# A change to a kernel

A Trainium2 kernel in raw Bass. Each change is traced through the code before it is run; then its result is given, and at the end why.

## The inputs

From the reference program:

~~~python
D_MODEL = 1024
BATCH = 1
SEQ = 512
DEPTH = 1
DEC_BATCH = 8
DEC_SEQ = 1
PAST_LEN = 1024
PAGE_SIZE = 128
LRU_WIDTH = D_MODEL // 2
LRU_BLOCKS = 8
LRU_BLOCK = LRU_WIDTH // LRU_BLOCKS
CONV_WIDTH = 4
LRU_C = 8.0
N_HEADS = 8
N_KV_HEADS = 2
HEAD_DIM = 64
Q_PER_KV = N_HEADS // N_KV_HEADS
ATTN_WIDTH = N_HEADS * HEAD_DIM
KV_WIDTH = N_KV_HEADS * HEAD_DIM
WINDOW = 128
BLOCK = 128
MIX_WIDTH = LRU_WIDTH + ATTN_WIDTH
IN_WIDTH = 2 * LRU_WIDTH + ATTN_WIDTH + 2 * KV_WIDTH
SPLITS = (LRU_WIDTH, 2 * LRU_WIDTH, 2 * LRU_WIDTH + ATTN_WIDTH, 2 * LRU_WIDTH + ATTN_WIDTH + KV_WIDTH)
N_GROUPS = 4
EXPERTS_PER_GROUP = 8
N_EXPERTS = N_GROUPS * EXPERTS_PER_GROUP
TOP_K = 2
D_EXPERT = D_MODEL // 4
DEEPNORM_ALPHA = (2.0 * DEPTH) ** 0.25
DEEPNORM_BETA = (8.0 * DEPTH) ** -0.25
LN_EPS = 1e-5
RMS_EPS = 1e-6
kernel_name = 'hymba_rglru_swa_sink_hier_moe_deepnorm_step'
~~~

The reference program's inputs, by name, type and shape:

~~~text
x_prompt: float32 [1, 512, 1024]
x_sample: float32 [8, 1, 1024]
c_prompt: float32 [1, 1024]
c_sample: float32 [8, 1024]
state_conv: float32 [1, 8, 3, 512]
state_h: float32 [1, 8, 512]
cache_k: float32 [1, 8, 128, 2, 64]
cache_v: float32 [1, 8, 128, 2, 64]
w_ada: float32 [1, 1024, 6144]
b_ada: float32 [1, 6144]
w_in: float32 [1, 1024, 1792]
conv_w: float32 [1, 4, 512]
conv_b: float32 [1, 512]
w_rg_a: float32 [1, 8, 64, 64]
b_rg_a: float32 [1, 8, 64]
w_rg_x: float32 [1, 8, 64, 64]
b_rg_x: float32 [1, 8, 64]
lru_lambda: float32 [1, 512]
sinks: float32 [1, 8]
g_lru: float32 [1, 512]
g_attn: float32 [1, 512]
w_out: float32 [1, 1024, 1024]
ln1_g: float32 [1, 1024]
ln1_b: float32 [1, 1024]
w_group: float32 [1, 1024, 4]
b_group: float32 [1, 4]
w_router: float32 [1, 4, 1024, 8]
b_router: float32 [1, 4, 8]
w_gate: float32 [1, 32, 1024, 256]
w_up: float32 [1, 32, 1024, 256]
w_down: float32 [1, 32, 256, 1024]
ln2_g: float32 [1, 1024]
ln2_b: float32 [1, 1024]
~~~

## The kernel

This version passes the check below. Parts that the changes do not touch are left out, as marked.

~~~python
import concourse.bass as bass
from concourse import mybir
from contextlib import ExitStack
F32 = mybir.dt.float32
BF16 = mybir.dt.bfloat16
I32 = mybir.dt.int32
U32 = mybir.dt.uint32
ALU = mybir.AluOpType
ACT = mybir.ActivationFunctionType
AX = mybir.AxisListType
P = 128
D = 1024
KD = D // P
T = 512
NS = 8
NT = T + NS
TT = T // P
HALF = 256
NC = NS + 1
W = 512
FW = W // P
# ... lines 22 to 27 left out
NG, EPG, NE = 4, 8, 32
DE = 256
CAP = 64
NPAIR = NE // 2
MAXSTEP = (2 * NT + (CAP - 1) * NPAIR) // CAP
RING = 4
AHEAD = RING - 1
TURNS = (MAXSTEP + RING - 1) // RING
MINTURNS = NPAIR // RING
NSTEP = RING * TURNS + RING
# ... lines 38 to 43 left out
CONV = T + CW - 1 + NS * CW
XC = CONV - (CW - 1)
S0 = T + CW - 1
XH = XC // 2
def build(nc, A, O):
# ... lines 49 to 55 stand in the diff
            here += v
        small_at = [here]
        def place(name, shape, off, dt=F32):
            return nc.alloc_sbuf_tensor_at(name, shape, dt, offset=off)
        def row(name, shape, region, off, dt=F32):
            return place(name, shape, at[region] + off, dt)
        def small(name, shape, dt=F32):
# ... lines 63 to 66 left out
            t = place(name, shape, small_at[0], dt)
# ... lines 68 to 71 left out
        def late(name, shape, dt=F32):
            n = 4
            for d in shape[1:]:
                n *= d
            t = row(name, shape, "w", late_at[0], dt)
            late_at[0] += (n + 31) // 32 * 32
            assert late_at[0] <= size["w"]
            return t
        x_tok = row("x_tok", [P, TT + 1, D], "x", 0)
# ... lines 81 to 109 left out
        tails = row("tails", [20, FW, P], "m", 18048)
        mod = row("mod", [P, 5, D], "m", 0)
        sq = row("sq", [P, 2 * FW, NT], "h", 0)
        smod = row("smod", [NS, 4, D], "h", 0)
        ada = row("ada", [P, 4, 2048], "r", 0)
        win = row("win", [P, 3, KD, 256], "r", 32768)
        crow = row("crow", [NC, D], "r", 57344)
        csil = row("csil", [NC, D], "r", 61440)
        fill = row("fill", [P, 2 * NSTEP], "r", 65536, I32)
        prm = row("prm", [40, P], "r", 66784)
        stt_in = row("stt_in", [32, W], "r", 67296)
        b_row = row("b_row", [P, 3, 512], "y", 4 * NT * 4)
        cT = row("cT", [P, KD, 32], "r", 96448)
        mT = row("mT", [P, 2, KD, NC], "r", 97472)
        qT = row("qT", [P, FW, NT], "r", 71744)
        kTz = row("kTz", [P, NKV, 2, T], "r", 57344)
        vtok = row("vtok", [P, TT, P], "r", 65536)
        kvT = row("kvT", [P, 2, NT], "r", 67584)
        PT = row("PT", [P, 2, NKV, G * P], "r", 80064)
        Pm = [row("P0", [P, NH, 2 * P], "r", 88256), row("P1", [P, NH, 2 * P], "h", 4 * NT * 4)]
        u = row("u", [P, 2, D], "r", 73728)
        h2 = row("h2", [P, 2, D], "r", 81920)
        h2T = row("h2T", [P, KD, NT], "r", 49152)
        wr = row("wr", [P, KD, NG + NE], "r", 94208)
        LGT = row("LGT", [NG + NE, NT], "r", 90112)
        rs = row("rs", [P, 264], "r", 96448)
# ... lines 136 to 142 stand in the diff
        ident = small("ident", [P, P])
        mask = small("mask", [P, 2, P])
# ... lines 145 to 147 left out
        iota_e = small("iota_e", [P, NE])
        iota_i = small("iota_i", [P, NE], I32)
        pair_id = small("pair_id", [P, TT + 1, 2, 2], I32)
# ... lines 151 to 165 left out
        brt = small("brt", [NG + NE, 1])
# ... lines 167 to 169 left out
        hot = small("hot", [P, TT + 1, NE], BF16)
        wt = small("wt", [P, TT + 1, 2])
        oh = small("oh", [P, TT + 1, 2, NE])
        rank = small("rank", [P, TT + 1, 2])
        slot = small("slot", [P, TT + 1, 2], U32)
        pmax = late("pmax", [P, NPAIR])
        pnum_i = late("pnum_i", [P, 2, NPAIR], I32)
        pnum = late("pnum", [P, NPAIR])
        pend = late("pend", [P, NPAIR])
        pend_i = late("pend_i", [P, NPAIR], I32)
        pbase = late("pbase", [P, NPAIR, 2])
        base_of = late("base_of", [P, TT + 1, 2])
        sgrid_i = row("sgrid_i", [P, NSTEP, NPAIR], "y", 0, I32)
        sgrid = row("sgrid", [P, NSTEP, NPAIR], "y", 4096)
        past = row("past", [P, NSTEP, NPAIR], "y", 8192)
        ohb = row("ohb", [P, (TT + 1) * 2, NE], "y", 10496)
        LG = row("LG", [P, TT + 1, NG + NE], "y", 11776)
        le = row("le", [P, TT + 1, NE], "y", 12512)
        cand = row("cand", [P, TT + 1, NE], "y", 13152)
        eq = row("eq", [P, TT + 1, NE], "y", 13792)
        gt = row("gt", [P, 4, TT + 1, NG], "y", 14432)
# ... lines 191 to 197 stand in the diff
        idx_all = late("idx_all", [P, NSTEP, 2], I32)
        gidx = late("gidx", [P, RING], I32)
        sidx = late("sidx", [P, RING], I32)
        mark = small("mark", [P, 1])
# ... lines 202 to 207 stand in the diff
            return ctx.enter_context(nc.semaphore(name))
        c_in, x_in, small_in, kv_in, brow_in, wrg_in = (sem(n) for n in ("c_in", "x_in", "small_in", "kv_in", "brow_in", "wrg_in"))
        ada_in = [sem(f"ada_in{i}") for i in range(4)]
# ... lines 211 to 217 stand in the diff
        small_ps, small_ready = sem("small_ps"), sem("small_ready")
        ada_used, m_ready, m_stored = sem("ada_used"), sem("m_ready"), sem("m_stored")
        mT_ps, mT_ready = sem("mT_ps"), sem("mT_ready")
        h_v, h_a = sem("h_v"), sem("h_a")
        win_ps, zin_ready = sem("win_ps"), sem("zin_ready")
        xc_ready, gate_ps, gate_tanh, decay_ready = sem("xc_ready"), sem("gate_ps"), sem("gate_tanh"), sem("decay_ready")
# ... lines 224 to 230 stand in the diff
        S_ps, S_masked, nb_ready, exp_done, rden_ready, P_ready, Pv_ready = (sem(n) for n in (
            "S_ps", "S_masked", "nb_ready", "exp_done", "rden_ready", "P_ready", "Pv_ready"))
        PT_ps, PT_ready, O_ps, O_stored = (sem(n) for n in ("PT_ps", "PT_ready", "O_ps", "O_stored"))
        sq_ready, ss_sum_ps, ms_ready, rs_ready, rT_ready = (sem(n) for n in (
            "sq_ready", "ss_sum_ps", "ms_ready", "rs_ready", "rT_ready"))
        yg_ready, L_ps, A_ps, L_ready, A_used = (sem(n) for n in (
# ... lines 237 to 243 stand in the diff
            "top_ready", "top_exp", "hot_ready", "rank_ps", "mod2_ready", "slot_ready"))
        tab_init, tab_done, count_ps, steps_ready, grid_ready = (sem(n) for n in (
            "tab_init", "tab_done", "count_ps", "steps_ready", "grid_ready"))
        idx_in, idx_ready = sem("idx_in"), sem("idx_ready")
        X_in = [sem(f"X_in{j}") for j in range(RING)]
        XT_ps, XT_v, XT_a, gu_ps, silu_done, z_ready, zT_ps, zT_ready, y_ps, y_v, y_a = (sem(n) for n in (
            "XT_ps", "XT_v", "XT_a", "gu_ps", "silu_done", "z_ready", "zT_ps", "zT_ready", "y_ps", "y_v", "y_a"))
        y_out = [sem(f"y_out{j}") for j in range(RING)]
        experts_done, yy_in, out_ready, out_done = sem("experts_done"), [sem(f"yy_in{i}") for i in range(TT + 1)], sem("out_ready"), [sem("out_done0"), sem("out_done1")]
        f_used, xhat2_ready = sem("f_used"), sem("xhat2_ready")
        state_done, cache_done = sem("state_done"), sem("cache_done")
        dve_step, act_step, pool_step = sem("dve_step"), sem("act_step"), sem("pool_step")
# ... lines 256 to 258 left out
        HALVES = [(0, HALF), (HALF, NT - HALF)]
        TILES = [(t, P) for t in range(TT)] + [(TT, NS)]
# ... lines 261 to 263 left out
        wg_d = A["w_gate"][0].rearrange("e (p k) f -> e p k f", k=KD)
        wu_d = A["w_up"][0].rearrange("e (p k) f -> e p k f", k=KD)
        wd_d = A["w_down"][0].rearrange("e (p k) d -> e p k d", k=2)
        @block.sync
        def _(sp):
            sp.dma_start(crow[0:NS, :], A["c_sample"][:, :]).then_inc(c_in, 16)
            sp.dma_start(crow[NS:NC, :], A["c_prompt"][:, :]).then_inc(c_in, 16)
            sp.dma_start(x_tok[:, 0:TT, :], A["x_prompt"][0].rearrange("(t p) d -> p t d", p=P)).then_inc(x_in, 16)
            sp.dma_start(x_tok[0:NS, TT, :], A["x_sample"].rearrange("b s d -> (b s) d")).then_inc(x_in, 16)
# ... lines 273 to 277 left out
            wi = pair_rows(A["w_in"][0])
            for n, c in enumerate(WCH):
                if n >= 3:
                    sp.wait_ge(win_ps, 4 * (n - 2))
# ... lines 282 to 291 stand in the diff
                for g in range(4):
                    c0 = r * 2048 + g * 512
                    sp.dma_start(md[:, c0:c0 + 512], m_sb[32 * g:32 * g + NC, r, :]).then_inc(m_stored, 16)
# ... lines 295 to 302 stand in the diff
            for n, i in enumerate((2, 4, 3)):
                sp.dma_start(mod[:, n, :], m_dram[NS:NC, i, :].broadcast_to((P, D))).then_inc(mod_in, 16)
# ... lines 305 to 311 stand in the diff
            for g in range(NG):
                sp.dma_start(wr[:, :, NG + g * EPG:NG + (g + 1) * EPG], pair_rows(A["w_router"][0, g])).then_inc(wr_in, 16)
# ... lines 314 to 348 stand in the diff
                    sp.dma_start(yy[0:n, t, c, :], y_dram[c * NT + t * P:c * NT + t * P + n, :]).then_inc(yy_in[t], 16)
            yp = O[0][0].rearrange("(t p) d -> t p d", p=P)
            for t, n in TILES:
# ... lines 352 to 357 left out
        def _(pool):
            steps = [0]
            def link(ins):
                steps[0] += 1
                ins.then_inc(pool_step, 1)
                pool.wait_ge(pool_step, steps[0])
            def step(ins):
                steps[0] += 1
                ins.then_inc(pool_step, 1)
# ... lines 367 to 396 left out
            for j in range(4):
                pool.dma_start(b_row[32 * j:32 * j + NC, :, :],
                               A["b_ada"].rearrange("a (r j n) -> a r j n", r=3, j=4)[:, :, j, :].broadcast_to((NC, 3, 512))).then_inc(brow_in, 16)
            for g, a in enumerate(("w_rg_a", "w_rg_x")):
# ... lines 401 to 404 left out
            for j in range(KD, 3 * KD):
                pool.wait_ge(ada_used, j - 3)
                pool.dma_start(ada[:, j % 4, :], wa[:, j % KD, (j // KD) * 2048:(j // KD + 1) * 2048]).then_inc(ada2_in[j % 4], 16)
                if j == 2 * KD:
                    pool.wait_ge(tab_init, 16)
# ... lines 410 to 416 stand in the diff
            pool.dma_start(O[3][0], rows_[11:12, :]).then_inc(state_done, 16)
            pool.dma_start(O[7][0], rows_[12:20, :]).then_inc(state_done, 16)
            pool.wait_ge(vt_ready, 3)
# ... lines 420 to 427 left out
                    pool.tensor_scalar(Pm[b % 2][:, h, keys], Pm[b % 2][:, h, keys], rden[:, b % 2, h:h + 1], None,
                                       ALU.mult).then_inc(P_ready, 1)
# ... lines 430 to 436 stand in the diff
            pool.wait_ge(tab_init, 16)
            for t, n in TILES:
                pool.wait_ge(xhat_ready, t + 1)
                link(pool.tensor_tensor(x_tok[0:n, t, :], u[0:n, t % 2, :], mod[0:n, 3, :], ALU.mult))
                pool.tensor_tensor(x_tok[0:n, t, :], x_tok[0:n, t, :], mod[0:n, 4, :], ALU.add).then_inc(x1_ready, 1)
# ... lines 442 to 444 left out
            link(pool.iota(sgrid_i[:, :, :], pattern=[[1, NSTEP], [0, NPAIR]], base=0, channel_multiplier=0))
            pool.tensor_copy(sgrid[:, :, :], sgrid_i[:, :, :]).then_inc(grid_ready, 1)
            pool.wait_ge(slot_ready, 1)
            for t, n in TILES:
                for c in range(2):
                    pool.indirect_dma_start(table[:, :], bass.IndirectOffsetOnAxis(ap=slot[0:n, t, c:c + 1], axis=0),
                                            pair_id[0:n, t, c, :], None, bounds_check=2 * NSTEP * CAP - 1,
                                            oob_is_err=False).then_inc(tab_done, 16)
            pool.wait_ge(tab_done, 16 * 2 * (TT + 1))
            pool.wait_ge(h2_stored[0], 16 * (TT // 2 + 1))
            pool.wait_ge(h2_stored[1], 16 * (TT // 2))
            for h in range(2):
                pool.dma_start(idx_all[CAP * h:CAP * h + CAP, :, :],
                               table[NSTEP * CAP * h:NSTEP * CAP * (h + 1), :].rearrange("(s j) w -> j s w", j=CAP)).then_inc(idx_in, 16)
# ... lines 459 to 463 left out
            def gather(j, s, n):
                pool.tensor_copy(gidx[:, j:j + 1], idx_all[:, bass.ds(s, 1), 0]).then_inc(idx_ready, 1)
                pool.wait_ge(idx_ready, counted(n + 1))
                pool.indirect_dma_start(X[:, j, :], None, h_dram[:, :],
                                        bass.IndirectOffsetOnAxis(ap=gidx[:, j:j + 1], axis=0),
                                        bounds_check=NT - 1, oob_is_err=False).then_inc(X_in[j], 16)
            def scatter(j, s):
# ... lines 471 to 473 left out
                pool.tensor_copy(sidx[:, j:j + 1], idx_all[:, bass.ds(s, 1), 1]).then_inc(idx_ready, 1)
# ... lines 475 to 500 left out
            for t, n in TILES:
# ... lines 502 to 504 left out
                pool.tensor_tensor(yout[0:n, t % 2, :], ff[0:n, t % 2, :], mod[0:n, 4, :], ALU.add).then_inc(out_ready, 1)
        @block.scalar
        def _(act):
            steps = [0]
            def link(ins):
                steps[0] += 1
                ins.then_inc(act_step, 1)
                act.wait_ge(act_step, steps[0])
# ... lines 513 to 519 left out
            act.dma_start(sinks8[:, 0, :], A["sinks"].broadcast_to((P, NH))).then_inc(small_in, 16)
# ... lines 521 to 525 left out
            act.dma_start(brt[0:NG, :], A["b_group"].rearrange("a g -> g a")).then_inc(kv_in, 16)
            act.dma_start(brt[NG:NG + NE, :], A["b_router"][0].rearrange("g (e a) -> (g e) a", a=1)).then_inc(kv_in, 16)
# ... lines 528 to 533 left out
            for k in range(1, KD, 2):
                act.wait_ge(xT_ps, k + 1)
                act.activation(hT[:, k, 0:T], B[k % 4][:, :], ACT.Copy).then_inc(xT_a, 1)
# ... lines 537 to 540 left out
            for k in range(1, KD, 2):
                act.activation(hT[:, k, 0:T], hT[:, k, 0:T], ACT.Identity, scale=mT[:, 1, k, NS:NC],
                               bias=mT[:, 0, k, NS:NC]).then_inc(h_a, 1)
# ... lines 544 to 556 left out
            for q, f in enumerate(ORDER):
                b0 = (q % 2) * 2
                if q < FW:
# ... lines 560 to 564 left out
                    act.activation(xb[:, q % 2, CW - 1 + HALF:CW - 1 + T], B[b0 + 1][:, 0:T - HALF], ACT.Copy).then_inc(zin_ready, 1)
                    act.activation(xb[:, q % 2, S0 + CW - 1:CONV:CW], B[b0 + 1][:, T - HALF:NT - HALF], ACT.Copy).then_inc(zin_ready, 1)
# ... lines 567 to 632 left out
            def mixer_out(t, n):
                act.wait_ge(L_ps, t + 1)
                if t >= 2:
                    act.wait_ge(x1_ready, t - 1)
# ... lines 637 to 645 left out
            def copy_h2T(t, n):
                act.wait_ge(h2T_ps, 2 * t + 2)
                act.activation(h2T[:, 4:8, t * P:t * P + n], B[5][:, :].rearrange("p (k m) -> p k m", m=P)[:, :, 0:n], ACT.Copy).then_inc(h2T_a, 1)
# ... lines 649 to 662 left out
            def turn(i, peeled):
                for j in range(RING):
                    n = RING * i + j
                    act.wait_ge(gu_ps, n + 1)
                    act.activation(silu_g[:, :], B[2 + j % 2][:, 0:DE], ACT.Silu).then_inc(silu_done, 1)
# ... lines 668 to 670 left out
                    act.wait_ge(y_ps, n + 1)
                    if not peeled:
                        act.wait_ge(y_out[j], 16 * i)
                    act.activation(yo[:, j, 512:D], B[6][:, :], ACT.Copy).then_inc(y_a, 1)
# ... lines 675 to 692 left out
        def _(dve):
            steps = [0]
            def link(ins):
                steps[0] += 1
                ins.then_inc(dve_step, 1)
                dve.wait_ge(dve_step, steps[0])
            def step(ins):
                steps[0] += 1
                ins.then_inc(dve_step, 1)
# ... lines 702 to 705 left out
            dve.tensor_copy(cT[:, :, 0:NC], B[7][:, 0:KD * 16].rearrange("p (k c) -> p k c", c=16)[:, :, 0:NC]).then_inc(cT_ready, 1)
            for k in range(0, KD, 2):
                dve.wait_ge(xT_ps, k + 1)
                dve.tensor_copy(hT[:, k, 0:T], B[k % 4][:, :]).then_inc(xT_v, 1)
            dve.wait_ge(xs_ps, 1)
            dve.tensor_copy(hT[:, :, T:NT], B[6][:, 0:KD * NS].rearrange("p (k b) -> p k b", b=NS)).then_inc(xT_v, 1)
# ... lines 712 to 758 left out
            for k in range(0, KD, 2):
                dve.tensor_scalar(hT[:, k, 0:T], hT[:, k, 0:T], mT[:, 1, k, NS:NC], mT[:, 0, k, NS:NC], ALU.mult, ALU.add).then_inc(h_v, 1)
            link(dve.tensor_tensor(hT[:, :, T:NT], hT[:, :, T:NT], mT[:, 1, :, 0:NS], ALU.mult))
            dve.tensor_tensor(hT[:, :, T:NT], hT[:, :, T:NT], mT[:, 0, :, 0:NS], ALU.add).then_inc(h_v, 1)
# ... lines 763 to 782 left out
            def lru(f):
# ... lines 784 to 792 left out
                link(dve.tensor_tensor_scan(yT[:, f, 0:T], aa[:, 0:T], ti[:, 0:T], 0.0, ALU.mult, ALU.add))
                link(dve.tensor_tensor(yT[:, f, T:NT], aa[:, S0:XC:CW], stT[:, f, 24:32], ALU.mult))
                link(dve.tensor_tensor(yT[:, f, T:NT], yT[:, f, T:NT], ti[:, S0:XC:CW], ALU.add))
                dve.tensor_copy(tail_in[:, f, 11:20], yT[:, f, T - 1:NT]).then_inc(lru_done, 1)
# ... lines 797 to 806 left out
                dve.tensor_tensor(yT[:, f, :], yT[:, f, :], gel[:, f, :], ALU.mult).then_inc(ylru, 1)
            dve.wait_ge(vt_ps, 1)
# ... lines 809 to 816 stand in the diff
                for half in range(2):
                    dve.tensor_copy(qz[64 * kv:64 * kv + 64, :, kv * G + half:(kv + 1) * G:2].rearrange("p b i -> p i b"),
                                    qT[64 * half:64 * half + 64, 2 * kv:2 * kv + 2, T:NT]).then_inc(qz_ready, 1)
            dve.wait_ge(kv_ready, 2)
            dve.tensor_copy(kbT[:, :, WIN:WIN + 1], kvT[:, 0, T:NT].rearrange("p (b a) -> p b a", a=1)).then_inc(qz_ready, 1)
# ... lines 822 to 926 left out
            def modulate2(t, n):
                scale = mod[:, 1, :] if t < TT else smod[0:NS, 1, :]
                shift = mod[:, 2, :] if t < TT else smod[0:NS, 2, :]
                dve.wait_ge(xhat_ready, t + 1)
                if t >= 2:
                    dve.wait_ge(h2_stored[t % 2], 16 * (t // 2))
# ... lines 933 to 935 left out
            def copy_h2T(t, n):
                dve.wait_ge(h2T_ps, 2 * t + 1)
                dve.tensor_copy(h2T[:, 0:4, t * P:t * P + n], B[4][:, :].rearrange("p (k m) -> p k m", m=P)[:, :, 0:n]).then_inc(h2T_v, 1)
            dve.wait_ge(mod2_ready, 1)
            for i in range(TT + 2):
                if i == TT:
                    dve.wait_ge(mod2_ready, 2)
                if i <= TT:
                    residual(*TILES[i])
                if i >= 1:
                    copy_h2T(*TILES[i - 1])
# ... lines 947 to 955 stand in the diff
                return iota_e[:, 0:n].rearrange("p (a n) -> p a n", a=1).broadcast_to((P, TT + 1, n))
            def first_of(value, best, n, out):
# ... lines 958 to 964 left out
            step(dve.tensor_copy(LG[:, 0:TT, :], B[6][:, 0:TT * (NG + NE)].rearrange("p (t e) -> p t e", e=NG + NE)))
            step(dve.tensor_copy(LG[0:NS, TT, :], B[6][0:NS, TT * (NG + NE):(TT + 1) * (NG + NE)]))
            settle()
            link(dve.tensor_reduce(col[:, 0, :], LG[:, :, 0:NG], AX.X, ALU.max))
            dve.tensor_tensor(gt[:, 0, :, :], LG[:, :, 0:NG], per_tile(col[:, 0, :], NG), ALU.subtract).then_inc(top_ready, 1)
            first_of(LG[:, :, 0:NG], col[:, 0, :], NG, gt[:, 2, :, :])
            link(dve.tensor_scalar(gt[:, 3, :, :], gt[:, 2, :, :], 1.0, -NEG, ALU.subtract, ALU.mult))
            for e in range(EPG):
                step(dve.tensor_tensor(le[:, :, e::EPG], LG[:, :, NG + e::EPG], gt[:, 3, :, :], ALU.add))
            settle()
            link(dve.tensor_reduce(col[:, 1, :], le[:, :, :], AX.X, ALU.max))
            first_of(le[:, :, :], col[:, 1, :], NE, oh[:, :, 0, :])
# ... lines 977 to 986 left out
            link(dve.tensor_tensor_scan(pend[:, :], ones[:, 0:NPAIR], pnum[:, :], 0.0, ALU.mult, ALU.add))
            step(dve.tensor_copy(pend_i[:, :], pend[:, :]))
            link(dve.tensor_tensor(pmax[:, :], pend[:, :], pnum[:, :], ALU.subtract))
            for h in range(2):
                step(dve.tensor_scalar(pbase[:, :, h], pmax[:, :], float(CAP), float(h * NSTEP * CAP), ALU.mult, ALU.add))
            settle()
            link(dve.tensor_tensor(ohb[:, :, :], oh[:, :, :, :].rearrange("p t c e -> p (t c) e"),
                                   pbase[:, :, :].rearrange("p (a n) h -> p a (n h)", a=1).broadcast_to((P, (TT + 1) * 2, NE)), ALU.mult))
            link(dve.tensor_reduce(base_of[:, :, :].rearrange("p t c -> p (t c)"), ohb[:, :, :], AX.X, ALU.add))
            dve.wait_ge(rank_ps, 1)
            for c in range(2):
                step(dve.tensor_tensor(rk[:, c::2, :], oh[:, :, c, :], B[7][:, 0:(TT + 1) * NE].rearrange("p (t e) -> p t e", e=NE), ALU.mult))
# ... lines 999 to 1006 left out
            dve.wait_ge(grid_ready, 1)
# ... lines 1008 to 1015 stand in the diff
            dve.wait_ge(steps_ready, 1)
# ... lines 1017 to 1019 left out
            def turn(i, peeled):
                for j in range(RING):
# ... lines 1022 to 1025 left out
                    dve.tensor_tensor(z[:, :], silu_g[:, :], B[2 + j % 2][:, DE:2 * DE], ALU.mult).then_inc(z_ready, 1)
                    copy_XT(j + 1, n + 1)
                    dve.wait_ge(y_ps, n + 1)
# ... lines 1029 to 1033 left out
            with dve.Fori(1, MINTURNS) as i:
                turn(i, False)
            nturns = dve.value_load(turns[0:1, 0:1], min_val=MINTURNS, max_val=TURNS)
# ... lines 1037 to 1043 stand in the diff
                f = yy[0:n, t, 0, :]
                link(dve.scalar_tensor_tensor(out=f, in0=yy[0:n, t, 1, :], scalar=wt[0:n, t, 1:2], in1=f, op0=ALU.mult, op1=ALU.add))
                link(dve.tensor_tensor(f, f, gate, ALU.mult))
                link(dve.scalar_tensor_tensor(out=f, in0=x_tok[0:n, t, :], scalar=ALPHA, in1=f, op0=ALU.mult, op1=ALU.add))
# ... lines 1048 to 1052 left out
                dve.tensor_tensor(ff[0:n, t % 2, :], f, mod[0:n, 3, :], ALU.mult).then_inc(xhat2_ready, 1)
        @block.tensor
        def _(pe):
            pe.wait_ge(consts, 1)
            pe.wait_ge(csil_ready, 1)
            for k in range(KD):
                last = pe.transpose(B[7][:, 16 * k:16 * k + NC], csil[:, k::KD], ident[0:NC, 0:NC])
# ... lines 1060 to 1149 left out
            pe.transpose(B[5][:, 0:P], kvT[:, 0, T - P:T], ident[:, :])
            for n in range(2):
                last = pe.transpose(B[5][0:NS, (1 + n) * P:(2 + n) * P], kvT[:, n, T:NT], ident[:, :])
            last.then_inc(vt_ps, 1)
            pe.wait_ge(lru_done, FW)
# ... lines 1155 to 1166 stand in the diff
            pe.wait_ge(kcT_ready, 2)
            pe.wait_ge(qz_ready, 5)
# ... lines 1169 to 1237 left out
            def project_out(t, n):
# ... lines 1239 to 1250 left out
                else:
                    pe.wait_ge(L_ready, 2 * t)
                    for f in range(FW):
                        for g in range(2):
                            for c in range(2):
                                j = 2 * g + c
                                last = pe.matmul(B[0][32 * j:32 * j + n, :], yT[:, FW * g + f, T:NT],
                                                 wout[:, FW * g + f, c * 512:(c + 1) * 512], start=(f == 0), stop=(f == FW - 1))
                    last.then_inc(L_ps, 1)
            def transpose_h2(t, n):
                pe.wait_ge(h2_ready, t + 1)
                if t == 0:
                    pe.wait_ge(rT_ready, 3)
                else:
                    pe.wait_ge(h2T_v, t)
                    pe.wait_ge(h2T_a, t)
                for k in range(KD):
                    last = pe.transpose(B[4 + k // 4][:, (k % 4) * P:(k % 4) * P + n], h2[0:n, t % 2, k::KD], ident[0:n, 0:n])
                    if k % 4 == 3:
                        last.then_inc(h2T_ps, 1)
            def logits(bank, c0, cn):
                for k in range(KD):
                    last = pe.matmul(B[bank][0:NG + NE, 0:cn], wr[:, k, :], h2T[:, k, c0:c0 + cn], start=(k == 0), stop=(k == KD - 1))
                last.then_inc(lgT_ps, 1)
# ... lines 1275 to 1292 stand in the diff
            last.then_inc(lg_ps, 1)
            pe.wait_ge(hot_ready, 1)
            for t, n in TILES:
                last = pe.matmul(B[5][:, 0:NE], ones_bf[0:n, :], hot[0:n, t, :], start=(t == 0), stop=(t == TT))
            last.then_inc(count_ps, 1)
            for t in range(TT + 1):
                for t2 in range(t):
                    pe.matmul(B[7][:, t * NE:(t + 1) * NE], ones_bf[:, :], hot[:, t2, :], start=(t2 == 0), stop=False)
                last = pe.matmul(B[7][:, t * NE:(t + 1) * NE], tri[:, :], hot[:, t, :], start=(t == 0), stop=True)
# ... lines 1302 to 1304 left out
                    last = pe.transpose(B[half][:, (k % 4) * P:(k % 4 + 1) * P], X[:, j, k::KD], ident[:, :])
                last.then_inc(XT_ps, 1)
# ... lines 1307 to 1322 stand in the diff
                    pe.wait_ge(X_in[(j + 1) % RING], 16 * i + 16 + (16 if j == RING - 1 else 0))
# ... lines 1324 to 1328 left out
                    transpose_X((j + 1) % RING, i, 1)
                    pe.wait_ge(zT_ready, n + 1)
# ... lines 1331 to 1344 stand in the diff
            transpose_X(0, 0, 0)
            transpose_X(0, 0, 1)
            turn(0, True)
            with pe.Fori(1, MINTURNS) as i:
                turn(i, False)
            nturns = pe.value_load(turns[0:1, 0:1], min_val=MINTURNS, max_val=TURNS)
            with pe.Fori(MINTURNS, TURNS) as i:
                with pe.If(nturns > i):
                    turn(i, False)
_INS = ["x_prompt", "x_sample", "c_prompt", "c_sample", "state_conv", "state_h", "cache_k", "cache_v", "w_ada", "b_ada",
        "w_in", "conv_w", "conv_b", "w_rg_a", "b_rg_a", "w_rg_x", "b_rg_x", "lru_lambda", "sinks", "g_lru", "g_attn",
        "w_out", "ln1_g", "ln1_b", "w_group", "b_group", "w_router", "b_router", "w_gate", "w_up", "w_down",
        "ln2_g", "ln2_b"]
_OUTS = [(1, T, D), (NS, 1, D), (1, 1, CW - 1, W), (1, 1, W), (1, 1, WIN, NKV, HD), (1, 1, WIN, NKV, HD),
         (1, NS, CW - 1, W), (1, NS, W), (1, NS, WIN, NKV, HD), (1, NS, WIN, NKV, HD)]
def kernel(**inputs):
# ... lines 1361 to 1365 left out
    for name in _INS:
        a = np.ascontiguousarray(inputs[name])
        arrays[f"in_{name}"] = a
        A[name] = nc.dram_tensor(f"in_{name}", a.shape, mybir.dt.from_np(a.dtype), kind="ExternalInput").ap()
# ... lines 1370 to 1374 left out
~~~

## The check

Each version is built for the chip and then run in the instruction-level simulator with its race detector on. The run must end, and the outputs must be finite and agree with the reference within bounds. A version can fail by a data race, a semaphore race, a deadlock, NaN or inf, wrong values, a read of memory that it has not written, or a refusal by the build. The simulator fills memory that was never written with NaN and refuses most reads of bytes that still belong to an earlier tile.

## Change 1, to the kernel above

~~~diff
--- before.py
+++ after.py
@@ -49,7 +49,7 @@
     ctx = ExitStack()
     with ctx:
         base = (nc.sbuf_base + 63) // 64 * 64
-        size = {"x": 20480, "h": 16640, "y": 16640, "w": 32768, "m": 20480, "r": 98304}
+        size = {"y": 16640, "w": 32768, "x": 20480, "h": 16640, "m": 20480, "r": 98304}
         at, here = {}, base
         for k, v in size.items():
             at[k] = here
@@ -136,7 +136,8 @@
         gb = row("gb", [P, D], "r", 67584)
         EXW = 2 * KD * DE + 2 * D
         GU = 2 * KD * DE
-        wex = row("wex", [P, 4, EXW], "r", 0)
+        SETS = 3
+        wex = [row("wex0", [P, 2, EXW], "r", 0), row("wex1", [P, 2, EXW], "r", 8 * EXW), row("wex2", [P, 2, EXW], "x", 0)]
         yy = row("yy", [P, TT + 1, 2, D], "r", 0)
         ff = row("ff", [P, 2, D], "r", 81920)
         yout = row("yout", [P, 2, D], "w", 0)
@@ -191,7 +192,7 @@
         col = late("col", [P, 8, TT + 1])
         rk = late("rk", [P, (TT + 1) * 2, NE])
         spair = late("spair", [P, NSTEP])
-        spair_i = late("spair_i", [P, NSTEP], I32)
+        third = late("third", [P, NSTEP], I32)
         place_i = late("place_i", [P, NSTEP], I32)
         wneed = late("wneed", [P, NSTEP], I32)
         turns = late("turns", [P, 2], I32)
@@ -202,6 +203,7 @@
         B = [ctx.enter_context(nc.psum_tensor(f"B{i}", [P, 512], F32)) for i in range(8)]
         m_dram = nc.dram_tensor("m_dram", (NC, 6, D), F32).ap()
         h_dram = nc.dram_tensor("h_dram", (NT, D), F32).ap()
+        x1_dram = nc.dram_tensor("x1_dram", (NT, D), F32).ap()
         y_dram = nc.dram_tensor("y_dram", (2 * NT, D), F32).ap()
         table = nc.dram_tensor("table", (2 * NSTEP * CAP, 2), I32).ap()
         def sem(name):
@@ -211,7 +213,7 @@
         ada2_in = [sem(f"ada2_in{i}") for i in range(4)]
         win_in = [sem(f"win_in{i}") for i in range(3)]
         wout_in, mod_in, smod_in, lnp_in, wr_in = (sem(n) for n in ("wout_in", "mod_in", "smod_in", "lnp_in", "wr_in"))
-        w_in, w_ready = [sem(f"w_in{i}") for i in range(2)], sem("w_ready")
+        w_in, w_ready = [sem(f"w_in{i}") for i in range(SETS)], sem("w_ready")
         consts, sink_zero, kz_zero = sem("consts"), sem("sink_zero"), sem("kz_zero")
         csil_ready, cT_ps, cT_ready = sem("csil_ready"), sem("cT_ps"), sem("cT_ready")
         xT_ps, xT_v, xT_a, xs_ps = sem("xT_ps"), sem("xT_v"), sem("xT_a"), sem("xs_ps")
@@ -224,7 +226,7 @@
         bnorm_ready, broot_ready, lru_done, gelu_ready = sem("bnorm_ready"), sem("broot_ready"), sem("lru_done"), sem("gelu_ready")
         sp_exp, ylru = sem("sp_exp"), sem("ylru")
         kv_ready, q_ready = sem("kv_ready"), sem("q_ready")
-        vt_ps, vt_ready, tail_ps, tail_ready = sem("vt_ps"), sem("vt_ready"), sem("tail_ps"), sem("tail_ready")
+        vt_ps, vt_ready = sem("vt_ps"), sem("vt_ready")
         kcT_ps, kcT_ready, qz_ready, ss_ps = sem("kcT_ps"), sem("kcT_ready"), sem("qz_ready"), sem("ss_ps")
         snb_ready, sexp_done, sP_ready, sPT_ps, sPT_ready, sO_ps, sO_stored = (sem(n) for n in (
             "snb_ready", "sexp_done", "sP_ready", "sPT_ps", "sPT_ready", "sO_ps", "sO_stored"))
@@ -237,7 +239,7 @@
             "yg_ready", "L_ps", "A_ps", "L_ready", "A_used"))
         var_ready, std_ready, norm_ready, xhat_ready, x1_ready, h2_ready = (sem(n) for n in (
             "var_ready", "std_ready", "norm_ready", "xhat_ready", "x1_ready", "h2_ready"))
-        h2_stored = [sem("h2_stored0"), sem("h2_stored1")]
+        h2_stored, x1_stored = [sem("h2_stored0"), sem("h2_stored1")], sem("x1_stored")
         h2T_ps, h2T_v, h2T_a, lgT_ps, lgT_ready, lg_ps = (sem(n) for n in (
             "h2T_ps", "h2T_v", "h2T_a", "lgT_ps", "lgT_ready", "lg_ps"))
         top_ready, top_exp, hot_ready, rank_ps, mod2_ready, slot_ready = (sem(n) for n in (
@@ -282,10 +284,16 @@
                 sp.dma_start(win[:, n % 3, :, :], wi[:, :, c * 256:(c + 1) * 256]).then_inc(win_in[n % 3], 16)
             sp.wait_ge(ada_used, 24)
             sp.wait_ge(win_ps, 2 * len(ORDER))
-            def load_expert(e, s, par_):
-                sp.dma_start(wex[:, s, 0:KD * DE], wg_d[e].rearrange("p k f -> p (k f)")).then_inc(w_in[par_], 16)
-                sp.dma_start(wex[:, s, KD * DE:GU], wu_d[e].rearrange("p k f -> p (k f)")).then_inc(w_in[par_], 16)
-                sp.dma_start(wex[:, s, GU:EXW], wd_d[e].rearrange("p k d -> p (k d)")).then_inc(w_in[par_], 16)
+            def load_expert(e, p, q):
+                got = w_in[p % SETS]
+                to = wex[p % SETS]
+                if isinstance(e, int):
+                    g, u_, d = (w[e].rearrange("p k f -> p (k f)") for w in (wg_d, wu_d, wd_d))
+                else:
+                    g, u_, d = (w[bass.ds(e, 1)].rearrange("a p k f -> p (a k f)") for w in (wg_d, wu_d, wd_d))
+                sp.dma_start(to[:, q, 0:KD * DE], g).then_inc(got, 16)
+                sp.dma_start(to[:, q, KD * DE:GU], u_).then_inc(got, 16)
+                sp.dma_start(to[:, q, GU:EXW], d).then_inc(got, 16)
             md = m_dram.rearrange("i a n -> i (a n)")
             for r in (1, 2):
                 sp.wait_ge(m_ready, 2 * r)
@@ -295,8 +303,8 @@
             sp.wait_ge(ylru, FW)
             sp.wait_ge(m_stored, 16 * 8)
             sp.dma_start(wout[:, :, :], A["w_out"][0].rearrange("(f p) n -> p f n", p=P)).then_inc(wout_in, 16)
-            for s in range(2):
-                load_expert(s, s, 0)
+            for q in range(2):
+                load_expert(q, 0, q)
             sp.wait_ge(sO_stored, 2)
             sp.wait_ge(state_done, 16 * 8)
             sp.wait_ge(cache_done, 16 * 3)
@@ -305,7 +313,7 @@
             sp.dma_start(mod[:, 3, :], A["ln1_g"].broadcast_to((P, D))).then_inc(mod_in, 16)
             sp.dma_start(mod[:, 4, :], A["ln1_b"].broadcast_to((P, D))).then_inc(mod_in, 16)
             sp.wait_ge(ss_sum_ps, 1)
-            for n, i in enumerate((2, 4, 3, 5)):
+            for n, i in enumerate((2, 4, 3)):
                 sp.dma_start(smod[:, n, :], m_dram[0:NS, i, :]).then_inc(smod_in, 16)
             sp.wait_ge(O_stored, 2 * TT)
             sp.dma_start(wr[:, :, 0:NG], pair_rows(A["w_group"][0])).then_inc(wr_in, 16)
@@ -314,35 +322,43 @@
             for t, n in TILES:
                 sp.wait_ge(h2_ready, t + 1)
                 sp.dma_start(h_dram[t * P:t * P + n, :], h2[0:n, t % 2, :]).then_inc(h2_stored[t % 2], 16)
+                sp.wait_ge(x1_ready, t + 1)
+                sp.dma_start(x1_dram[t * P:t * P + n, :], x_tok[0:n, t, :]).then_inc(x1_stored, 16)
             sp.wait_ge(lgT_ps, 2)
-            load_expert(2, 2, 1)
+            load_expert(2, 1, 0)
             sp.wait_ge(lg_ps, 1)
-            sp.wait_ge(x1_ready, TT + 1)
             sp.wait_ge(h2_stored[0], 16 * (TT // 2 + 1))
             sp.wait_ge(h2_stored[1], 16 * (TT // 2))
-            load_expert(3, 3, 1)
+            load_expert(3, 1, 1)
+            sp.wait_ge(x1_stored, 16 * (TT + 1))
+            for q in range(2):
+                load_expert(4 + q, 2, q)
             for n, a in ((3, "ln2_g"), (4, "ln2_b")):
                 sp.dma_start(mod[:, n, :], A[a].broadcast_to((P, D))).then_inc(lnp_in, 16)
-            sp.dma_start(mod[:, 0, :], m_dram[NS:NC, 5, :].broadcast_to((P, D))).then_inc(lnp_in, 16)
-            sp.wait_ge(w_in[0], 96)
-            sp.sem_inc(w_ready, 1)
+            for p in range(2):
+                sp.wait_ge(w_in[p], 96)
+                sp.sem_inc(w_ready, 1)
             sp.wait_ge(steps_ready, 1)
-            def load_pair(i, par_):
-                last_step = sp.value_load(pend_i[0:1, bass.ds(2 * i + (par_ - 2), 1)], min_val=1, max_val=MAXSTEP)
+            def load_pair(i, j):
+                last_step = sp.value_load(pend_i[0:1, bass.ds(SETS * i + (j - SETS), 1)], min_val=1, max_val=MAXSTEP)
                 sp.wait_ge(y_ps, last_step)
                 for q in range(2):
-                    e = 4 * i + (2 * par_ + q)
-                    s = 2 * par_ + q
-                    sp.dma_start(wex[:, s, 0:KD * DE], wg_d[bass.ds(e, 1)].rearrange("a p k f -> p (a k f)")).then_inc(w_in[par_], 16)
-                    sp.dma_start(wex[:, s, KD * DE:GU], wu_d[bass.ds(e, 1)].rearrange("a p k f -> p (a k f)")).then_inc(w_in[par_], 16)
-                    sp.dma_start(wex[:, s, GU:EXW], wd_d[bass.ds(e, 1)].rearrange("a p k d -> p (a k d)")).then_inc(w_in[par_], 16)
-                sp.wait_ge(w_in[1 - par_], 96 * i + 96 * par_)
+                    load_expert(2 * SETS * i + (2 * j + q), j, q)
+                sp.wait_ge(w_in[(j - 1) % SETS], 96 * i + (96 if j else 0))
                 sp.sem_inc(w_ready, 1)
-            with sp.Fori(1, NPAIR // 2) as i:
-                load_pair(i, 0)
-                load_pair(i, 1)
-            sp.wait_ge(w_in[1], 96 * (NPAIR // 2))
+            with sp.Fori(1, NPAIR // SETS) as i:
+                for j in range(SETS):
+                    load_pair(i, j)
+            for j in range(NPAIR % SETS):
+                load_pair(NPAIR // SETS, j)
+            sp.wait_ge(w_in[(NPAIR - 1) % SETS], 96 * ((NPAIR - 1) // SETS + 1))
             sp.sem_inc(w_ready, 1)
+            last_step = sp.value_load(pend_i[0:1, NPAIR - 2:NPAIR - 1], min_val=1, max_val=MAXSTEP)
+            sp.wait_ge(y_ps, last_step)
+            sp.dma_start(mod[:, 0, :], m_dram[NS:NC, 5, :].broadcast_to((P, D))).then_inc(lnp_in, 16)
+            sp.dma_start(smod[:, 3, :], m_dram[0:NS, 5, :]).then_inc(lnp_in, 16)
+            sp.dma_start(x_tok[:, 0:TT, :], x1_dram[0:T, :].rearrange("(t p) d -> p t d", p=P)).then_inc(lnp_in, 16)
+            sp.dma_start(x_tok[0:NS, TT, :], x1_dram[T:NT, :]).then_inc(lnp_in, 16)
             sp.wait_ge(experts_done, 1)
             for t, n in TILES:
                 for c in range(2):
@@ -410,7 +426,7 @@
                     pool.wait_ge(cT_ps, 1)
                     pool.memset(kTz[:, :, :, :], 0.0).then_inc(kz_zero, 1)
                     pool.memset(qz[:, :, :], 0.0).then_inc(kz_zero, 1)
-            pool.wait_ge(tail_ready, 1)
+            pool.wait_ge(vt_ready, 4)
             rows_ = tails[:, :, :].rearrange("r f p -> r (f p)")
             pool.dma_start(O[2][0, 0], rows_[0:3, :]).then_inc(state_done, 16)
             pool.dma_start(O[6][0, :, CW - 2, :], rows_[3:11, :]).then_inc(state_done, 16)
@@ -430,7 +446,7 @@
             pool.wait_ge(mod_in, 16 * 5)
             for rows_, n, got in ((mod, P, None), (smod, NS, smod_in)):
                 if got is not None:
-                    pool.wait_ge(got, 64)
+                    pool.wait_ge(got, 48)
                 link(pool.tensor_tensor(gb[0:n, :], rows_[0:n, 1, :], mod[0:n, 4, :], ALU.mult))
                 link(pool.tensor_tensor(rows_[0:n, 2, :], rows_[0:n, 2, :], gb[0:n, :], ALU.add))
                 pool.tensor_tensor(rows_[0:n, 1, :], rows_[0:n, 1, :], mod[0:n, 3, :], ALU.mult).then_inc(mod2_ready, 1)
@@ -809,8 +825,8 @@
             dve.tensor_copy(vtok[:, :, :], B[4][:, :].rearrange("p (t d) -> p t d", d=P)).then_inc(vt_ready, 1)
             dve.tensor_copy(klast[:, :], B[5][:, 0:P]).then_inc(vt_ready, 1)
             dve.tensor_copy(knv[:, :, :], B[5][0:NS, P:3 * P].rearrange("p (c d) -> p c d", d=P)).then_inc(vt_ready, 1)
-            dve.wait_ge(tail_ps, 1)
-            dve.tensor_copy(tails[:, :, :], B[6][0:20, :].rearrange("p (f d) -> p f d", d=P)).then_inc(tail_ready, 1)
+            dve.wait_ge(vt_ps, 2)
+            dve.tensor_copy(tails[:, :, :], B[6][0:20, :].rearrange("p (f d) -> p f d", d=P)).then_inc(vt_ready, 1)
             dve.wait_ge(kz_zero, 2)
             dve.wait_ge(q_ready, 2 * FW)
             for kv in range(NKV):
@@ -947,9 +963,9 @@
                 if i <= TT:
                     modulate2(*TILES[i])
             dve.wait_ge(lgT_ps, 1)
-            dve.tensor_scalar(LGT[:, 0:T], B[6][0:NG + NE, 0:T], brt[:, 0:1], None, ALU.add).then_inc(lgT_ready, 1)
+            dve.tensor_scalar(LGT[:, 0:T - P], B[6][0:NG + NE, 0:T - P], brt[:, 0:1], None, ALU.add).then_inc(lgT_ready, 1)
             dve.wait_ge(lgT_ps, 2)
-            dve.tensor_scalar(LGT[:, T:NT], B[7][0:NG + NE, 0:NS], brt[:, 0:1], None, ALU.add).then_inc(lgT_ready, 1)
+            dve.tensor_scalar(LGT[:, T - P:NT], B[7][0:NG + NE, 0:P + NS], brt[:, 0:1], None, ALU.add).then_inc(lgT_ready, 1)
             def per_tile(v, n):
                 return v.rearrange("p (t a) -> p t a", a=1).broadcast_to((P, TT + 1, n))
             def numbers(n):
@@ -1008,8 +1024,10 @@
             link(dve.tensor_tensor(past[:, :, :], sgrid[:, :, :],
                                    pend[:, :].rearrange("p (a n) -> p a n", a=1).broadcast_to((P, NSTEP, NPAIR)), ALU.is_ge))
             link(dve.tensor_reduce(spair[:, :], past[:, :, :], AX.X, ALU.add))
-            link(dve.tensor_copy(spair_i[:, :], spair[:, :]))
-            step(dve.tensor_scalar(place_i[:, :], spair_i[:, :], 1, None, ALU.bitwise_and))
+            link(dve.tensor_scalar(third[:, :], spair[:, :], 11.0, None, ALU.mult))
+            link(dve.tensor_scalar(third[:, :], third[:, :], 5, None, ALU.arith_shift_right))
+            step(dve.scalar_tensor_tensor(out=place_i[:, :], in0=third[:, :], scalar=float(-SETS), in1=spair[:, :],
+                                          op0=ALU.mult, op1=ALU.add))
             step(dve.tensor_scalar(wneed[:, :], spair[:, :], float(NPAIR - 1), 1.0, ALU.min, ALU.add))
             link(dve.tensor_scalar(turns[:, 1:2], pend[:, NPAIR - 1:NPAIR], float(RING - 1), None, ALU.add))
             dve.tensor_scalar(turns[:, 0:1], turns[:, 1:2], 2, None, ALU.arith_shift_right).then_inc(steps_ready, 1)
@@ -1037,7 +1055,7 @@
             with dve.Fori(MINTURNS, TURNS) as i:
                 with dve.If(nturns > i):
                     turn(i, False)
-            dve.wait_ge(lnp_in, 48)
+            dve.wait_ge(lnp_in, 96)
             for t, n in TILES:
                 gate = mod[:, 0, :] if t < TT else smod[0:NS, 3, :]
                 dve.wait_ge(f_used, t + 1)
@@ -1155,12 +1173,12 @@
             pe.wait_ge(gate_tanh, 4 * FW)
             for f in range(FW):
                 last = pe.transpose(B[6][0:20, f * P:(f + 1) * P], tail_in[:, f, :], ident[:, :])
-            last.then_inc(tail_ps, 1)
+            last.then_inc(vt_ps, 1)
             for b in range(NS):
                 if b == 4:
                     pe.wait_ge(gate_tanh, 4 * FW)
                 if b == 0:
-                    pe.wait_ge(tail_ready, 1)
+                    pe.wait_ge(vt_ready, 4)
                 last = pe.transpose(B[6 + b // 4][:, (b % 4) * P:(b % 4 + 1) * P], kc[:, b, :], ident[:, :])
                 if b % 4 == 3:
                     last.then_inc(kcT_ps, 1)
@@ -1275,18 +1293,18 @@
             for i in range(TT + 2):
                 if i <= TT:
                     project_out(*TILES[i])
-                if i >= 1:
-                    transpose_h2(*TILES[i - 1])
                 if i == TT:
                     pe.wait_ge(wr_in, 16 * 5)
                     pe.wait_ge(O_stored, 2 * TT)
                     pe.wait_ge(sO_stored, 2)
-                    pe.wait_ge(h2T_v, TT)
-                    pe.wait_ge(h2T_a, TT)
-                    logits(6, 0, T)
+                    pe.wait_ge(h2T_v, TT - 1)
+                    pe.wait_ge(h2T_a, TT - 1)
+                    logits(6, 0, T - P)
+                if i >= 1:
+                    transpose_h2(*TILES[i - 1])
             pe.wait_ge(h2T_v, TT + 1)
             pe.wait_ge(h2T_a, TT + 1)
-            logits(7, T, NS)
+            logits(7, T - P, P + NS)
             pe.wait_ge(lgT_ready, 2)
             for t, n in TILES:
                 last = pe.transpose(B[6][0:n, t * (NG + NE):(t + 1) * (NG + NE)], LGT[:, t * P:t * P + n], ident[0:NG + NE, 0:NG + NE])
@@ -1307,16 +1325,16 @@
             def turn(i, peeled):
                 for j in range(RING):
                     n = RING * i + j
-                    place = pe.value_load(place_i[0:1, bass.ds(n, 1)], min_val=0, max_val=1)
+                    place = pe.value_load(place_i[0:1, bass.ds(n, 1)], min_val=0, max_val=SETS - 1)
                     need = pe.value_load(wneed[0:1, bass.ds(n, 1)], min_val=1, max_val=NPAIR)
                     pe.wait_ge(w_ready, need)
                     pe.wait_ge(XT_v, n + 1)
                     pe.wait_ge(XT_a, n + 1)
-                    for pl in range(2):
-                        with pe.If(place > 0 if pl else place < 1):
+                    for pl in range(SETS):
+                        with pe.If(place == pl):
                             for k in range(KD):
                                 for q in range(2):
-                                    gu = wex[:, 2 * pl + q, 0:GU].rearrange("p (c k f) -> p c k f", c=2, k=KD)
+                                    gu = wex[pl][:, q, 0:GU].rearrange("p (c k f) -> p c k f", c=2, k=KD)
                                     last = pe.matmul(B[2 + j % 2][64 * q:64 * q + 64, :], XT[:, j % 2, k, 64 * q:64 * q + 64],
                                                      gu[:, :, k, :], start=(k == 0), stop=(k == KD - 1))
                             last.then_inc(gu_ps, 1)
@@ -1331,14 +1349,14 @@
                     if not (peeled and j == 0):
                         pe.wait_ge(y_v, n)
                         pe.wait_ge(y_a, n)
-                    for pl in range(2):
-                        with pe.If(place > 0 if pl else place < 1):
+                    for pl in range(SETS):
+                        with pe.If(place == pl):
                             for k in range(2):
                                 for c in range(2):
                                     for q in range(2):
                                         dn = GU + k * D + c * 512
                                         last = pe.matmul(B[5 + c][64 * q:64 * q + 64, :], zT[:, k, 64 * q:64 * q + 64],
-                                                         wex[:, 2 * pl + q, dn:dn + 512], start=(k == 0), stop=(k == 1))
+                                                         wex[pl][:, q, dn:dn + 512], start=(k == 0), stop=(k == 1))
                             last.then_inc(y_ps, 1)
             pe.wait_ge(steps_ready, 1)
             pe.wait_ge(X_in[0], 16)
~~~

### Trace

1. Hunks in order.
   - Region dict: reordered to y, w, x, h, m, r.
   - `wex` becomes three tensors: r+0, r+8*EXW, x+0.
   - `spair_i` becomes `third`, same shape and dtype.
   - `x1_dram` is new.
   - `w_in` gets three semaphores, `x1_stored` is added, `tail_ps` and `tail_ready` go.
   - `load_expert(e, p, q)` replaces the old form. `smod` takes three rows early, and row 3 later on `lnp_in`.
   - x1 tiles are stored. Pairs 0, 1, 2 are preloaded, `load_pair` rotates by 3, and `mod[:, 0]`, `smod[:, 3]` and `x_tok` are reloaded at the tail.
   - Pool waits `vt_ready` 4 and `smod_in` 48.
   - Tail copy moves to `vt_ps` 2 and `vt_ready`.
   - LGT is split at T-P. `place_i` becomes a modulo 3. DVE waits `lnp_in` 96.
   - PE moves `logits(6, ...)` before `transpose_h2(3)`, and uses three `If` arms.

2. Bytes. EXW = 2*8*256 + 2*1024 = 6144, so one set is 2*6144*4 = 49152. wex0 is r 0..49152 and wex1 is r 49152..98304, exactly the size of r and the old addresses. wex2 starts at x: 20480 of x, 16640 of h, then 12032 of m. The new order puts x, h, m side by side, and every size is a multiple of 64. `mod` row 3 starts at m+12288, so rows 3 and 4 survive; rows 0 to 2, all of `smod` and all of `x_tok` are overwritten. The sum of the regions is unchanged.

3. Who still uses those bytes when `load_expert(4 + q, 2, q)` runs? The SP queue has passed `h2_ready` 5, `x1_ready` 5, `h2_stored` 48 and 32, and `x1_stored` 80. `modulate2` reads `mod` rows 1 and 2 and `smod` rows 1 and 2 before `h2_ready` 5. Row 0 gates the residual, which feeds `xhat_ready` and so `modulate2`. Pool's writes of `x_tok` are behind `x1_ready`, and the store's reads behind `x1_stored` 16*(TT+1) = 80. P1 in h was finished by `O_stored`. Other tensors of h stand in lines left out; `smod` already filled 16384 of its 16640 bytes until the end of the old kernel.

4. Did the old `x1_ready` wait guard expert 3? It lands on r 73728..98304, over u, h2, LGT and wr. The per-tile `sp.wait_ge(x1_ready, t + 1)` reaches 5 first, and `lg_ps` and both `h2_stored` waits remain. Expert 2 over `h2T` stays behind `lgT_ps` 2.

5. Can the new wait in the store loop lock up? `modulate2(2)` needs `h2_stored[0]` 16, from tile 0's store, issued before SP waits `x1_ready` 1. Tile 1's store needs `x1_ready` 1, which needs only `xhat_ready` 1 and Pool. For t=3, `h2_stored[1]` 16 needs tile 1's store, behind `x1_ready` 1, again earlier work. No cycle in the printed lines.

6. Weight rotation. Preload: w_in[0], [1], [2] get 96 each; `w_ready` becomes 2 after the two waits. i=1, j=0: pair 3, previous user at index 3+0-3 = 0, experts 6 and 7; waits w_in[2] >= 96 (pair 2), w_ready 3. j=1: pair 4, waits w_in[0] >= 192 (pair 3), w_ready 4. j=2: w_in[1] >= 192 (pair 4), w_ready 5. i=4, j=2: pair 14, experts 28 and 29, index 11, waits w_in[1] >= 480 (pair 13), w_ready 14. Remainder 16 % 3 = 1: pair 15, index 12, experts 30 and 31 as ints; waits w_in[2] >= 480, w_ready 15. Last: w_in[0] >= 96*6 = 576, w_ready 16.

7. Do two pairs share a semaphore in flight? Pair 6 on w_in[0] is issued after pair 4's turn waited for 192, so pair 3 has landed. The same holds for the others, and each wait is for the full total. This meets the DMA page of the Trainium skill, which warns that partial completions of a later DMA can fill the count of an earlier one.

8. Can PE starve? The step for pair 2 needs w_ready 3, which SP gives after `y_ps` reaches pend[0]. Pair 0's steps need only w_ready 1. In general w_ready p+1 needs pend[p-2], earlier work.

9. Place arithmetic: spair*11 >> 5 gives 0 for 0..2, 1 for 3..5 (33, 44, 55), 2 for 6..8 (66, 88), 3 for 9..11 (121), 4 for 12..14 (154), 5 for 15 and 16 (165, 176). Places are 0, 1, 2 in turn; 15 gives 0, and 16 gives 1. All values are small integers, exact in fp32. The shift is on I32, like `turns`. Each reader follows a `link`. `steps_ready` fires after the later link has waited for the stepped instructions.

10. What do padding steps read? Place 1 is wex1, holding pair 13, initialised and never reloaded. `wneed` caps at 16, which SP reaches. They never touch wex2, so the tail reloads do not meet them.

11. Tail reload: the last pair in set 2 is 14. SP waits `y_ps` >= pend_i[14], raised by PE's last down matmul, and matmuls complete in order. Pair 14's own DMA was waited at 480. `x1_dram` was complete by `x1_stored` 80. Sources: 512 rows plus rows 512..519. `lnp_in`: ln2_g, ln2_b, mod 0, smod 3 and two `x_tok` copies, 6*16 = 96, matching DVE's wait. `yy` over wex0 still waits for `experts_done`.

12. Logits: `logits(6, 0, 384)` reads tiles 0..2; PE waits `h2T_v` and `h2T_a` 3, which is three finished copies. `transpose_h2(3)` rewrites B4 and B5 after `h2T_v` 3. `logits(7, 384, 136)` waits for 5. DVE writes LGT 0:384 and 384:520 from matching widths. Both copies precede `lgT_ready` 2 and PE's reuse of B6. DVE's `copy_h2T(2)` runs at its i=3, so the moved wait is not circular. The banks used by the left-out part of `project_out` cannot be seen, but `project_out(4)` already preceded the logits.

13. Merged semaphores: PE raises `vt_ps` 1, then 2. DVE waits 1, makes three `vt_ready` increments, waits 2, makes the fourth. Pool and PE wait 4; Pool's later wait for 3 is already met. Single-engine increments keep it unambiguous. Two semaphores go and two arrive.

14. `smod_in`: three loads give 48, and Pool waits 48. DVE enters tile TT behind `mod2_ready` 2. A hidden wait for 64 cannot be excluded, nor judged.

15. PE arms: `place == pl` for 0, 1, 2 runs exactly one arm per step, so `gu_ps` and `y_ps` rise once. The comparison form is new beside `>` and `<`; the Trainium skill does not say how the builder takes it, and nothing printed speaks against it.

16. Weighing: counts, addresses and lifetimes close everywhere in the printed lines. The riskiest access is the `x_tok` and `mod[:, 0]` reload over wex2, closed by the `sp.wait_ge(y_ps, last_step)` on index NPAIR-2 together with place 1 for padding steps. The forecast is a pass, with some doubt left for unseen tensors and for the `==` condition.

Verdict before the run: it passes the check (chance of passing: 85 in 100).

### Result

The version passed the check.

## Why change 1 passed

A near version failed with a data race:

~~~text
RaceCondition: Single-core race (core 0)
WRITE(wex1_108) without proper synchronization with prior op READ(h2_101) that updates h2_stored0 to 48, but this WRITE only waited on h2_stored0 >= 32. Both are SDMA packets (numbered per (queue, engine) ring, over the whole run, in the order their producers registered them): prior is packets on HWDGE queue of SP (qSPDynamicHW) engines 0,1,2,3,4,5,6,7 (#55 on engine 0); current is packets on HWDGE queue of SP (qSPDynamicHW) engines 0,1,2,3,4,5,6,7,8,9,10,11,12,13,14,15 (#61 on engine 0): the two DMAs spray these bytes over their engines differently (or the simulator does not know which engine [cut]
[cut]
~~~

From that version to this one:

~~~diff
--- before.py
+++ after.py
@@ -328,8 +328,8 @@
             load_expert(2, 1, 0)
             sp.wait_ge(lg_ps, 1)
+            sp.wait_ge(h2_stored[0], 16 * (TT // 2 + 1))
+            sp.wait_ge(h2_stored[1], 16 * (TT // 2))
             load_expert(3, 1, 1)
             sp.wait_ge(x1_stored, 16 * (TT + 1))
-            sp.wait_ge(h2_stored[0], 16 * (TT // 2 + 1))
-            sp.wait_ge(h2_stored[1], 16 * (TT // 2))
             for q in range(2):
                 load_expert(4 + q, 2, q)
~~~

The tightest place is `load_expert(3, 1, 1)`. EXW is 6144, so this half of `wex1` covers r 73728 to 98304, and `h2` lies inside it at 81920 to 90112. The stores of `h2` to `h_dram` run on SDMA engines. Nothing on the PE path up to `lg_ps` shows that the last one has finished reading.

Tiles 0, 2 and 4 raise `h2_stored[0]`, to 48 in all. `sp.wait_ge(h2_stored[0], 16 * (TT // 2 + 1))` waits for exactly 48, and its partner waits for 32 on `h2_stored[1]`. Both stand before the load.

The near version put both waits after the load. Its message names WRITE(wex1) against READ(h2), with an update to 48 and only 32 waited for. The 32 is likely inherited from `modulate2(4)`, which waits `h2_stored[0]` for 16 * 2. The 48 is likely the store of tile 4. Sharing the SP queue gives no order here: the message says the two DMAs spray the bytes over their engines differently, and the Trainium skill's DMA page makes the completion semaphore the kernel author's ordering. The kernel before the change had both waits in front of the same load.

For wex2, the added `x1_stored` wait for 80 stands before the `4 + q` loads.

On a chip. No chip run of this version is shown, and a pass in the simulator leaves that open.

The trace in hindsight. The forecast was right. Step 4 decided it: it put expert 3 over `h2` and closed that with `lg_ps` and both `h2_stored` waits, the lines the near version moved. Step 2 has one false figure: "rows 0 to 2, all of `smod` and all of `x_tok` are overwritten". wex2 ends at m+12032 and `mod` row 2 at m+12288, so the last 256 bytes of row 2 survive; the conclusion about rows 3 and 4 stands. The other numbers recount, with w_in totals of 576, 480 and 480. The run settles, for the simulator, the doubts on `place == pl`, a hidden `smod_in` wait for 64, and unseen tensors in h. Steps 3, 12 and 14 leaned on left-out lines and said so.

To carry over. When a change reorders waits and loads around a buffer laid over another one, check that each DMA still reading the old bytes has its full completion count waited for before the overwriting DMA is issued, even when both are issued from the same queue.
